# A change to a kernel

A Trainium2 kernel in Tile for eight cores. Each change is traced through the code before it is run; then its result is given, and at the end why.

## The inputs

From the reference program:

~~~python
D_MODEL = 1024
BATCH = 1
SEQ = 512
DEPTH = 2
CHUNK = 64
N_META = 16
D_FF = 4 * D_MODEL
EPS = 1e-5
CONV_DIM = D_MODEL // 2
CONV_WIDTH = 31
POOL_DIM = D_MODEL // 2
POOL_WINDOWS = (2, 4, 8, 16)
POOL_GROUP = POOL_DIM // len(POOL_WINDOWS)
EVEN_IN = 2 * CONV_DIM + POOL_DIM
EVEN_MIX = CONV_DIM + POOL_DIM
GLA_HEADS = 4
GLA_DK = D_MODEL // 2
GLA_DV = D_MODEL
GLA_HK = GLA_DK // GLA_HEADS
GLA_HV = GLA_DV // GLA_HEADS
GLA_GATE_RANK = 16
GLA_GATE_NORM = 16.0
ODD_IN = 2 * GLA_DK + 2 * GLA_DV + GLA_GATE_RANK
N_EVEN = (DEPTH + 1) // 2
N_ODD = DEPTH // 2
kernel_name = "hybrid_conv_pool_gla_trunk"
_drawn_inputs = setup_float32
def setup_float32(seed: int = 0) -> dict:
    key = jax.random.key(0)
    ks = jax.random.split(key, 21)
    f32 = jnp.float32
    nrm = lambda k, shape, scale: jax.random.normal(k, shape, f32) * scale
    return {
        "x": nrm(ks[0], (BATCH, SEQ, D_MODEL), 1.0),
        "meta_tokens": nrm(ks[1], (N_META, D_MODEL), 1.0),
        "mix_norm_g": 1.0 + nrm(ks[2], (DEPTH, D_MODEL), 0.02),
        "ffn_norm_g": 1.0 + nrm(ks[3], (DEPTH, D_MODEL), 0.02),
        "ffn_w1": nrm(ks[4], (DEPTH, D_MODEL, D_FF), D_MODEL ** -0.5),
        "ffn_w2": nrm(ks[5], (DEPTH, D_FF, D_MODEL), D_FF ** -0.5),
        "cp_w_in": nrm(ks[6], (N_EVEN, D_MODEL, EVEN_IN), D_MODEL ** -0.5),
        "cp_conv_w": nrm(ks[7], (N_EVEN, CONV_WIDTH, CONV_DIM), CONV_WIDTH ** -0.5),
        "cp_conv_b": nrm(ks[8], (N_EVEN, CONV_DIM), 0.02),
        "cp_ln_g": 1.0 + nrm(ks[9], (N_EVEN, CONV_DIM), 0.02),
        "cp_ln_b": nrm(ks[10], (N_EVEN, CONV_DIM), 0.02),
        "cp_pool_w": nrm(ks[11], (N_EVEN, len(POOL_WINDOWS), POOL_GROUP, POOL_GROUP), POOL_GROUP ** -0.5),
        "cp_pool_scale": 1.0 + nrm(ks[12], (N_EVEN, POOL_DIM), 0.02),
        "cp_w_out": nrm(ks[13], (N_EVEN, EVEN_MIX, D_MODEL), EVEN_MIX ** -0.5),
        "gla_w_in": nrm(ks[14], (N_ODD, D_MODEL, ODD_IN), D_MODEL ** -0.5),
        "gla_gate_w2": nrm(ks[15], (N_ODD, GLA_GATE_RANK, GLA_DK), GLA_GATE_RANK ** -0.5),
        "gla_gate_b": nrm(ks[16], (N_ODD, GLA_DK), 0.02),
        "gla_head_g": 1.0 + nrm(ks[17], (N_ODD, GLA_HV), 0.02),
        "gla_w_out": nrm(ks[18], (N_ODD, GLA_DV, D_MODEL), GLA_DV ** -0.5),
        "final_norm_g": 1.0 + nrm(ks[19], (D_MODEL,), 0.02),
    }
def setup_float32(seed=0):
    import zlib
    import numpy as np
    out = dict(_drawn_inputs(seed))
    spreads = {}
    factors = {'cp_conv_b': 3.287,
     'cp_ln_g': 5.285,
     'cp_ln_b': 5.55,
     'cp_pool_scale': 4.45,
     'gla_gate_b': 8.0,
     'gla_head_g': 31.512,
     'final_norm_g': 8.083,
     'ffn_norm_g': 4.63}
    for name, (base, spread) in spreads.items():
        noise = np.random.default_rng([zlib.crc32(name.encode()), seed]).standard_normal(out[name].shape)
        drawn = base * np.exp(spread * noise) if base else spread * noise
        out[name] = __import__('jax').numpy.asarray(drawn.astype(out[name].dtype))
    for name, factor in factors.items():
        out[name] = (out[name] * factor).astype(out[name].dtype)
    return out
def setup_inputs():
    return {k: jnp.asarray(v).astype(jnp.bfloat16) for k, v in setup_float32(0).items()}
~~~

## The kernel

This version passes the check below. Parts that the changes do not touch are left out, as marked.

~~~python
from contextlib import ExitStack
import numpy as np
import ml_dtypes
from concourse import mybir, bass
A = mybir.ActivationFunctionType
O = mybir.AluOpType
BF = mybir.dt.bfloat16
F32 = mybir.dt.float32
G8 = [list(range(8))]
EPS = 1e-5
KT = 8
TA, TB = 34, 32
# ... lines 13 to 17 left out
def _consts():
    eye = np.eye(128, dtype=np.float32)
    ones = np.ones((128, 128), np.float32)
    mean512 = ones / 512
    t = np.arange(128)
    later = ((t[:, None] > t[None, :]) & (t[:, None] // 64 == t[None, :] // 64)).astype(np.float32)
    ind = (t[:, None] // 64 == np.arange(2)[None, :]).astype(np.float32)
    half = (t[:, None] % 64 == np.arange(64)[None, :]).astype(np.float32)
    shared = np.concatenate([eye, ones, later, ind, half, mean512], axis=1).astype(ml_dtypes.bfloat16)
    place = np.zeros((8, 128, 294), np.float32)
    inv = np.zeros((8, 4, 2, 34), np.float32)
    for c in range(8):
        off = max(34 * c - 46, 0)
        for i in range(64):
            tok = 34 * c - 30 + i
            rows = []
            if tok >= 16:
                rows.append((tok - 16 - off, i, 128 + i - 30))
            elif tok >= 0:
                rows.append((tok, 196 + i, 260 + i - 30))
            rows.append((64 + i, 64 + i, 162 + i - 30))
# ... lines 39 to 42 left out
        for g, w in enumerate(WINDOWS):
            inv[c, g, 0] = 1.0 / np.minimum(34 * c + np.arange(34) + 1, w)
            inv[c, g, 1] = 1.0 / w
    return (shared, place.astype(ml_dtypes.bfloat16), inv.reshape(8, 272))
def kernel(tc, ins, outs):
    nc = tc.nc
    V, S, P, T = nc.vector, nc.scalar, nc.gpsimd, nc.tensor
    c_shared, c_place, c_inv = _consts()
    d_shared = nc.inline_tensor(c_shared, name="kshared")
    d_place = nc.inline_tensor(c_place, name="kplace")
    d_inv = nc.inline_tensor(c_inv, name="kinvcount")
    pid = nc.sync.partition_id()
    with (
        tc.block(schedule_with_timeline_sim=True),
        tc.sbuf_pool(name="w", bufs=1) as wp,
        tc.sbuf_pool(name="act", bufs=1) as ap_,
        tc.sbuf_pool(name="tmp", bufs=2) as tp,
        tc.psum_pool(name="ps", bufs=5) as pp,
        tc.psum_pool(name="pq", bufs=3) as pq,
        ExitStack() as late_stack,
        ExitStack() as s0_stack,
    ):
        s0 = s0_stack.enter_context(tc.sbuf_pool(name="s0", bufs=1))
        def ps(name="ps"):
            return pp.tile([128, 512], F32, name=name, tag="ps")
        def qs(name="qs"):
            return pq.tile([128, 512], F32, name=name, tag="qs")
        s0_order = s0_stack.enter_context(tc.manual_schedule())
        xr = s0.tile([128, 1024], BF, name="xr")
        xm = s0.tile([16, 1024], BF, name="xm")
        cw = s0.tile([128, 128], BF, name="cw")
        vr0 = s0.tile([16, 128], BF, name="vr0")
        vr = s0.tile([36, 128], BF, name="vr")
        cst = wp.tile([128, 578], BF, name="cst")
        pls = s0.tile([128, 294], BF, name="pls")
        inv = s0.tile([128, 4, 68], F32, name="inv")
        xd = ins["x"][0]
        win = s0.tile([128, KT, 1536], BF, name="win")
        wd = ins["cp_w_in"][0].rearrange("(k p) f -> p k f", p=128)
        nc.scalar.dma_start(out=cst[:], in_=d_shared[:])
        nc.scalar.dma_start(out=cw[0:124, :], in_=ins["cp_conv_w"][0].rearrange("j (m p) -> (j m) p", p=128))
        nc.scalar.dma_start(out=cw[124:128, :], in_=ins["cp_conv_b"][0].rearrange("(m p) -> m p", p=128))
        nc.scalar.dma_start(out=vr0[:], in_=ins["mix_norm_g"].rearrange("l (k p) -> (l k) p", p=128))
        S.preload_act_table_set("natural_log_exp_and_others")
        nc.sync.dma_start(out=xr[64:128, :], in_=xd[bass.ds(pid * 32 + 224, 64), :])
        off = nc.s_assert_within(34 * pid - 34 * (pid >= 1) - 12 * (pid >= 2), 0, 192)
        nc.sync.dma_start(out=xr[0:64, :], in_=xd[bass.ds(off, 64), :])
        nc.gpsimd.dma_start(out=xm[:], in_=ins["meta_tokens"][:, :])
        nc.sync.dma_start(out=pls[:], in_=d_place[bass.ds(pid, 1)].rearrange("o p f -> (o p) f"))
        nc.gpsimd.dma_start(out=vr[0:16, :], in_=ins["ffn_norm_g"].rearrange("l (k p) -> (l k) p", p=128))
        nc.gpsimd.dma_start(out=vr[16:24, :], in_=ins["final_norm_g"].rearrange("(k p) -> k p", p=128))
        for i, n in enumerate(("cp_ln_g", "cp_ln_b", "cp_pool_scale")):
            nc.gpsimd.dma_start(out=vr[24 + 4 * i:28 + 4 * i, :], in_=ins[n][0].rearrange("(k p) -> k p", p=128))
        for c0 in (0, 512, 256, 768):
            nc.sync.dma_start(out=win[:, :, c0:c0 + 256], in_=wd[:, :, c0:c0 + 256])
        nc.sync.dma_start(out=inv[:].rearrange("p g t -> p (g t)"), in_=d_inv[bass.ds(pid, 1), :].broadcast_to([128, 272]))
        for c0 in (1024, 1280):
            nc.sync.dma_start(out=win[:, :, c0:c0 + 256], in_=wd[:, :, c0:c0 + 256])
        poolw = s0.tile([128, 4, 128], BF, name="poolw")
        nc.sync.dma_start(out=poolw[:], in_=ins["cp_pool_w"][0].rearrange("g c d -> c g d"))
        wout0 = s0.tile([128, KT, 1024], BF, name="wout0")
# ... lines 104 to 110 stand in the diff
            for _ in range(n):
                T.matmul(wps[:, 0:f], lhsT=warm[:, 0:128], rhs=warm[:, 0:f], start=True, stop=True)
        w1 = [wp.tile([128, KT, 512], BF, name=f"w1_{l}") for l in range(2)]
        w2 = [wp.tile([128, 4, 1024], BF, name=f"w2_{l}") for l in range(2)]
        wq = wp.tile([128, KT, 128], BF, name="wq")
        wkv = wp.tile([128, KT, 256], BF, name="wkv")
        wg = wp.tile([128, KT, 128], BF, name="wg")
        wr = wp.tile([128, KT, 16], BF, name="wr")
        w2b = wp.tile([33, 128], BF, name="w2b")
        hgr = wp.tile([128, 1], BF, name="hgr")
        V.memset(w2b[:], 0.0)
        epsb = ap_.tile([128, 1], F32, name="epsb")
        V.memset(epsb[:], EPS)
        onesb = s0.tile([128, 68], BF, name="onesb")
        V.memset(onesb[:], 1.0)
        ident = cst[:, 0:128]
        ones = cst[:, 128:256]
        later = cst[:, 256:384]
        ind = cst[:, 384:386]
        half = cst[:, 386:450]
        mean512 = cst[:, 450:578]
        chain = []
        def load(out, in_, after=None):
            i = nc.sync.dma_start(out=out, in_=in_)
            deps = ([after] if after is not None else []) + ([chain[-2]] if len(chain) >= 2 else [])
            for d in deps:
                tc.add_manual_dep(i.ins, d.ins.name, mybir.DependencyInfo(mybir.DependencyClass.Sync, mybir.DependencyReason.DATA), reason="pace loads")
            chain.append(i)
        def load_w1(l, after=None):
            v = ins["ffn_w1"][l].rearrange("(k p) f -> p k f", p=128)
            for h in range(2):
                load(w1[l][:, 4 * h:4 * h + 4], v[:, 4 * h:4 * h + 4], after)
        def load_w2(l, after=None):
            v = ins["ffn_w2"][l].rearrange("(k p) f -> p k f", p=128)
            for h in range(2):
                load(w2[l][:, :, 512 * h:512 * h + 512], v[:, :, 512 * h:512 * h + 512], after)
        def load_gla(after=None):
            gd = ins["gla_w_in"][0].rearrange("(k p) f -> p k f", p=128)
            hp = pid // 2
            load(wr[:], gd[:, :, 3072:3088], after)
            load(w2b[0:16, :], ins["gla_gate_w2"][0][:, bass.ds(hp * 128, 128)])
            load(w2b[32:33, :], ins["gla_gate_b"][:, bass.ds(hp * 128, 128)])
            load(hgr[:], ins["gla_head_g"][0, bass.ds((pid % 2) * 128, 128)].rearrange("(p o) -> p o", o=1))
            load(wkv[:, :, 0:128], gd[:, :, bass.ds(hp * 128 + 512, 128)])
            load(wkv[:, :, 128:256], gd[:, :, bass.ds(pid * 128 + 1024, 128)])
            load(wq[:], gd[:, :, bass.ds(hp * 128, 128)])
            load(wg[:], gd[:, :, bass.ds(pid * 128 + 2048, 128)])
            god = ins["gla_w_out"][0].rearrange("(k p) f -> p k f", p=128)
            for i in range(4):
                load(wout1[:, 2 * i:2 * i + 2], god[:, 2 * i:2 * i + 2])
        load_w1(0)
        def rstd_from(out, in_, n, power, parts=128):
            l = tp.tile(list(out.shape), F32, name="lnv", tag=f"lnv{out.shape[-1]}")
            S.activation(l[:], in_, A.Ln, bias=epsb[0:parts], scale=1.0 / n)
            S.activation(out, l[:], A.Exp, scale=float(power))
        def sigmoid(out, x, shape, tag):
            e = tp.tile(shape, F32, name="sge", tag=f"sge{shape[-1]}")
            S.activation(e[:], x, A.Exp, scale=-1.0)
            l = tp.tile(shape, F32, name="sgl", tag=f"sgl{shape[-1]}")
            S.activation(l[:], e[:], A.Ln, bias=1.0)
            S.activation(out, l[:], A.Exp, scale=-1.0)
        warmup(9)
        NT1 = NTAP + 1
        sqm = s0.tile([16, 1024], BF, name="sqm", tag="t1")
        ssm = s0.tile([16, 1], F32, name="ssm")
        V.scalar_tensor_tensor(sqm[:], in0=xm[:], scalar=1.0, in1=xm[:], op0=O.mult, op1=O.mult, accum_out=ssm[:])
        pt = qs()
        ptb = pt[:].bitcast(BF)
        T.transpose(ptb[:, 0:128], cw[:], ident)
        cwT = s0.tile([128, 4, NT1], BF, name="cwT")
        V.tensor_copy(cwT[:], ptb[:, 0:128].rearrange("p (j m) -> p m j", m=4))
        v0 = ap_.tile([128, 16], F32, name="v0")
        pt2 = qs()
# ... lines 184 to 186 left out
        mixg = [v0[:, 0:8], v0[:, 8:16]]
        warmup(9)
        diag = s0.tile([128, 4, NT1, 64], BF, name="diag")
        def build_diag(e, m, j0=0, j1=NT1):
            e.tensor_tensor(diag[:, m, j0:j1], half[:, None, :].broadcast_to([128, j1 - j0, 64]),
                            cwT[:, m, j0:j1, None].broadcast_to([128, j1 - j0, 64]), op=O.mult)
        build_diag(P, 0)
        build_diag(P, 1)
        rTs = []
        for n in "ab":
            rT = ap_.tile([33, 272], BF, name=f"rT{n}")
            P.memset(rT[:], 0.0)
            P.memset(rT[32:33, :], 1.0)
            rTs.append(rT)
        sq = s0.tile([128, 1024], BF, name="sqx", tag="t0")
        ss = s0.tile([128, 1], F32, name="ss")
        rs0 = s0.tile([128, 1], F32, name="rs0")
        rsm = s0.tile([16, 1], F32, name="rsm")
        S.activation(sq[:], xr[:], A.Square, accum_out=ss[:])
        build_diag(V, 2, 0, 16)
        rstd_from(rsm[:], ssm[:], 1024, -0.5, parts=16)
        rstd_from(rs0[:], ss[:], 1024, -0.5)
        V.tensor_scalar(pls[0:16, 196:260], pls[0:16, 196:260], rsm[:], None, op0=O.mult)
        V.tensor_scalar(pls[:, 0:128], pls[:, 0:128], rs0[:], None, op0=O.mult)
        uT = s0.tile([128, KT, 128], BF, name="uT")
        res = s0.tile([128, KT, 68], F32, name="res")
        plp = [ps(f"plp{i}") for i in range(4)]
        for i in range(4):
# ... lines 215 to 218 left out
                T.matmul(o_[:, 128:162], lhsT=xm[:, k * 128:(k + 1) * 128], rhs=pls[0:16, 260:294], start=False, stop=k % 2 == 1)
            pv = plp[i][:, 0:392].rearrange("p (k t) -> p k t", k=2)
            if i % 2 == 0:
                V.tensor_tensor(uT[:, 2 * i:2 * i + 2], pv[:, :, 0:128], mixg[0][:, 2 * i:2 * i + 2, None].broadcast_to([128, 2, 128]), op=O.mult)
            else:
                for k in range(2):
                    S.mul(uT[:, 2 * i + k], pv[:, k, 0:128], mixg[0][:, 2 * i + k:2 * i + k + 1])
        for i in range(4):
            S.copy(res[:, 2 * i:2 * i + 2], plp[i][:, 0:392].rearrange("p (k t) -> p k t", k=2)[:, :, 128:196])
        build_diag(V, 2, 16)
        build_diag(V, 3, 0, 16)
        glu = s0.tile([128, 4, 128], BF, name="glu")
        def z_block(o_, col):
            for k in range(KT):
                T.matmul(o_, lhsT=win[:, k, col:col + 128], rhs=uT[:, k], start=k == 0, stop=k == KT - 1)
        for h in range(2):
            pa = ps()
            for part in range(2):
                for mm in range(2):
                    z_block(pa[:, (part * 2 + mm) * 128:(part * 2 + mm + 1) * 128], part * 512 + h * 256 + mm * 128)
            gc = tp.tile([128, 256], F32, name="gc", tag="gc")
            V.tensor_scalar(gc[:], pa[:, 256:512], -40.0, None, op0=O.max)
            if h == 0:
                build_diag(V, 3, 16)
            sg = tp.tile([128, 256], F32, name="sg", tag="sg")
            sigmoid(sg[:], gc[:], [128, 256], "glu")
            for mm in range(2):
                V.tensor_tensor(glu[:, 2 * h + mm], pa[:, mm * 128:mm * 128 + 128], sg[:, mm * 128:mm * 128 + 128], op=O.mult)
        convb = s0.tile([128, 2, 4, 34], BF, name="convb")
        cps = [qs("cps0"), qs("cps1")]
        def conv_block(m):
            for j in range(NT1):
                for q in range(2):
                    hs = slice(64 * q, 64 * q + 64)
                    o_ = cps[q][hs, m * 68:(m + 1) * 68].rearrange("p (w t) -> p w t", w=2)
                    if j < NTAP:
                        rv = glu[hs, m].rearrange("p (w t) -> p w t", w=2)[:, :, j:j + 34]
                    else:
                        rv = onesb[hs].rearrange("p (w t) -> p w t", w=2)
                    T.matmul(o_, lhsT=diag[hs, m, j], rhs=rv, start=j == 0, stop=j == NTAP, tile_position=(64 * q, 64 * q))
        conv_block(0)
        conv_block(1)
        vT = ap_.tile([128, 36], F32, name="vT")
        pt3 = qs()
        ptb3 = pt3[:].bitcast(BF)
        T.transpose(ptb3[:, 0:36], vr[:], cst[0:36, 0:36])
        S.copy(vT[:], ptb3[:, 0:36])
        ffng = [vT[:, 0:8], vT[:, 8:16]]
        fing = vT[:, 16:24]
        lng, lnb, psc = (vT[:, 24 + 4 * i:28 + 4 * i] for i in range(3))
        pin = s0.tile([128, 4, 2, 64], F32, name="pin")
        pz = ps()
        for g in range(4):
            z_block(pz[:, g * 128:(g + 1) * 128], 1024 + g * 128)
            if g % 2:
                S.copy(pin[:, g - 1:g + 1].rearrange("p g w t -> p (g w t)"), pz[:, g * 128 - 128:g * 128 + 128])
        conv_block(2)
        pss = [pin]
        for i, (n, lo) in enumerate(((1, 16), (2, 18), (4, 22), (8, 30))):
# ... lines 278 to 283 stand in the diff
                            inv[:, g].rearrange("p (w t) -> p w t", w=2), op=O.mult)
# ... lines 285 to 317 stand in the diff
        for w in range(2):
            V.tensor_tensor(cx[:, w], cx[:, w], lrs[:, w, None, :].broadcast_to([128, 4, 34]), op=O.mult)
            V.tensor_tensor(cx[:, w], cx[:, w], lnb[:, :, None].broadcast_to([128, 4, 34]), op=O.add)
            V.tensor_scalar(cl[:, w], cx[:, w], -40.0, None, op0=O.max)
        for w in range(2):
            sigmoid(sgl[:, w], cl[:, w].rearrange("p m t -> p (m t)"), [128, 136], "ln")
        for w in range(2):
            V.tensor_tensor(mixc[:, w].rearrange("p m t -> p (m t)"), cx[:, w].rearrange("p m t -> p (m t)"), sgl[:, w], op=O.mult)
        wins = ((0, TA), (2, TB))
        op = [ps("op0"), ps("op1")]
        for w, (lo, t) in enumerate(wins):
            for m in range(KT):
                for k in range(4):
                    T.matmul(op[w][:, m * t:m * t + t], lhsT=wout0[:, 4 + k, m * 128:(m + 1) * 128], rhs=mixp[:, k, w * 34 + lo:w * 34 + lo + t],
                             start=m == 0 and k == 0, stop=False)
        h1 = []
        for w, (lo, t) in enumerate(wins):
            for m in range(KT):
                for k in range(4):
                    T.matmul(op[w][:, m * t:m * t + t], lhsT=wout0[:, k, m * 128:(m + 1) * 128], rhs=mixc[:, w, k, lo:lo + t],
                             start=False, stop=m == KT - 1 and k == 3)
            hw = ap_.tile([128, KT, t], F32, name=f"h1{w}")
            c0 = w * 34 + lo
            V.tensor_tensor(hw[:], op[w][:, 0:KT * t].rearrange("p (k t) -> p k t", k=KT), res[:, :, c0:c0 + t], op=O.add)
            h1.append(hw)
        s0_stack.close()
        late = late_stack.enter_context(tc.sbuf_pool(name="late", bufs=1, reuse_waits="tile"))
        wout1 = late.tile([128, KT, 1024], BF, name="wout1")
        class Ck:
            pass
        cks = []
        for name, t, hw in (("a", TA, h1[0]), ("b", TB, h1[1])):
            c = Ck()
            c.n, c.t, c.T = name, t, 8 * t
            c.h = hw[:]
            cks.append(c)
        def stat(c, power, tag):
            sq = ap_.tile([128, KT, c.t], BF, name=f"sq{tag}{c.n}")
            S.activation(sq[:], c.h, A.Square)
            p_ = qs()
            for k in range(KT):
                T.matmul(p_[:, 0:c.t], lhsT=ones, rhs=sq[:, k], start=k == 0, stop=k == KT - 1)
            r = ap_.tile([128, c.t], F32, name=f"r{tag}{c.n}")
            rstd_from(r[:], p_[:, 0:c.t], 1024, power)
            return r
        def gather(c, src, tag):
            dst = ap_.tile([128, KT, 8 * c.t], BF, name=f"full{tag}{c.n}", tag=f"full{c.n}")
            with tc.collective(replica_groups=G8, shared_outs=[dst[:]], sems=1, stream=c.n) as cc:
                (r,) = cc.sems
                inc = cc.remote_dma_broadcast_einops(dst[:], src[:], remote_sem=r, repeat="R p k t -> S p k (R t)")
                cc.wait_inc(r, inc, acquire=[dst[:]])
            return dst
        def gather_h(c, tag, g):
            hb = ap_.tile([128, KT, c.t], BF, name=f"hb{tag}{c.n}")
            c.hb = V.tensor_tensor(hb[:], c.h, g[:, :, None].broadcast_to([128, KT, c.t]), op=O.mult)
            return gather(c, hb, tag)
        def alltoall(c, src, width, tag):
            dst = late.tile([128, 8, width], BF, name=f"rx{tag}{c.n}", tag=f"rx{c.n}")
            with tc.collective(replica_groups=G8, shared_outs=[dst[:]], sems=1, stream=c.n) as cc:
                (r,) = cc.sems
# ... lines 378 to 503 stand in the diff
            for hd in range(4):
                for i in range(2):
                    T.matmul(pst[:, hd * c.t:(hd + 1) * c.t], lhsT=ones, rhs=osq[:, 2 * hd + i], start=i == 0, stop=i == 1)
            orr = ap_.tile([128, 4 * c.t], F32, name=f"orr{c.n}")
# ... lines 508 to 518 stand in the diff
                    T.matmul(p_[:, m * c.t:(m + 1) * c.t], lhsT=wout1[:, k, m * 128:(m + 1) * 128], rhs=onf[:, k], start=k == 0, stop=k == KT - 1)
            h3 = ap_.tile([128, KT, c.t], F32, name=f"h3{c.n}")
            V.tensor_tensor(h3[:], p_[:, 0:KT * c.t].rearrange("p (k t) -> p k t", k=KT), c.h, op=O.add)
            c.h = h3[:]
# ... lines 523 to 536 stand in the diff
                T.transpose(pb[0:c.t, k * 128:(k + 1) * 128], t2[:, k], ident)
            fo = ap_.tile([c.t, 1024], BF, name=f"fo{c.n}")
            S.copy(fo[:], pb[0:c.t, :])
            fin = late.tile([c.t, 8, 1024], BF, name=f"fin{c.n}")
            with tc.collective(replica_groups=G8, shared_outs=[fin[:]], sems=1, stream=c.n) as cc:
                (rr,) = cc.sems
                inc = cc.remote_dma_broadcast_einops(fin[:], fo[:], remote_sem=rr, repeat="R p f -> S p R f")
                cc.wait_inc(rr, inc, acquire=[fin[:]])
            if c.n == "a":
                nc.sync.dma_start(out=od[0:18, :], in_=fin[16:34, 0, :])
# ... lines 547 to 549 stand in the diff
~~~

## The check

Each version is built for the chip and then run in the instruction-level simulator with its race detector on. The run must end, and the outputs must be finite and agree with the reference within bounds. A version can fail by a data race, a semaphore race, a deadlock, NaN or inf, wrong values, a read of memory that it has not written, or a refusal by the build. The simulator fills memory that was never written with NaN and refuses most reads of bytes that still belong to an earlier tile. Tile gives a tile its slot at its first write; tiles of one tag take their slots in the order in which the code first writes them, while other ready work may be reordered; a deadlock over slots is found when the kernel is built.

## Change 1, to the kernel above

~~~diff
--- before.py
+++ after.py
@@ -104,7 +104,7 @@
         wod = ins["cp_w_out"][0].rearrange("(k p) f -> p k f", p=128)
         for i in (2, 3, 0, 1):
             nc.sync.dma_start(out=wout0[:, 2 * i:2 * i + 2], in_=wod[:, 2 * i:2 * i + 2])
-        warm = s0.tile([128, 512], BF, name="warm")
+        warm = wp.tile([128, 512], BF, name="warm")
         V.memset(warm[:], 0.0)
         wps = ps("wps")
         def warmup(n, f=512):
@@ -278,6 +278,20 @@
             nw = s0.tile([128, 4, 2, 64], F32, name=f"psum{i}", tag=f"t{i % 4}")
             V.tensor_tensor(nw[:, i:4, :, lo:64], pss[-1][:, i:4, :, lo:64], pss[-1][:, i:4, :, lo - n:64 - n], op=O.add)
             pss.append(nw)
+        conv_block(3)
+        for w in range(2):
+            for q, cp in enumerate((V.tensor_copy, S.copy)):
+                hs = slice(64 * q, 64 * q + 64)
+                cp(convb[hs, w], cps[q][hs, 0:272].rearrange("p (m w t) -> p w m t", m=4, w=2)[:, w])
+        st = qs("st")
+        for w in range(2):
+            for m in range(4):
+                T.matmul(st[:, w * 34:w * 34 + 34], lhsT=mean512, rhs=convb[:, w, m], start=m == 0, stop=m == 3)
+        cx = s0.tile([128, 2, 4, 34], F32, name="cx")
+        cxq = s0.tile([128, 2, 4, 34], BF, name="cxq")
+        for w in range(2):
+            V.tensor_tensor(cx[:, w], convb[:, w], st[:, None, w * 34:w * 34 + 34].broadcast_to([128, 4, 34]), op=O.subtract)
+            S.activation(cxq[:, w], cx[:, w], A.Square)
         pm = s0.tile([128, 4, 68], F32, name="pm")
         for g in range(4):
             V.tensor_tensor(pm[:, g].rearrange("p (w t) -> p w t", w=2), pss[g + 1][:, g, :, 30:64],
@@ -285,33 +299,19 @@
         pmb = s0.tile([128, 4, 68], BF, name="pmb")
         V.tensor_tensor(pmb[:].rearrange("p g (w t) -> p g w t", w=2), pm[:].rearrange("p g (w t) -> p g w t", w=2),
                         pin[:, :, :, 30:64], op=O.subtract)
-        conv_block(3)
+        lrs = s0.tile([128, 2, 34], F32, name="lrs")
+        st2 = qs("st2")
+        for w in range(2):
+            for m in range(4):
+                T.matmul(st2[:, w * 34:w * 34 + 34], lhsT=mean512, rhs=cxq[:, w, m], start=m == 0, stop=m == 3)
+            rstd_from(lrs[:, w], st2[:, w * 34:w * 34 + 34], 1, -0.5)
+        for w in range(2):
+            V.tensor_tensor(cx[:, w], cx[:, w], lng[:, :, None].broadcast_to([128, 4, 34]), op=O.mult)
         pw = qs("pw")
         for g in range(4):
             T.matmul(pw[:, g * 68:(g + 1) * 68], lhsT=poolw[:, g], rhs=pmb[:, g], start=True, stop=True)
         mixp = s0.tile([128, 4, 68], BF, name="mixp")
         V.tensor_tensor(mixp[:], pw[:, 0:272].rearrange("p (g t) -> p g t", g=4), psc[:, :, None].broadcast_to([128, 4, 68]), op=O.mult)
-        for w in range(2):
-            for q, cp in enumerate((V.tensor_copy, S.copy)):
-                hs = slice(64 * q, 64 * q + 64)
-                cp(convb[hs, w], cps[q][hs, 0:272].rearrange("p (m w t) -> p w m t", m=4, w=2)[:, w])
-        st = qs("st")
-        for w in range(2):
-            for m in range(4):
-                T.matmul(st[:, w * 34:w * 34 + 34], lhsT=mean512, rhs=convb[:, w, m], start=m == 0, stop=m == 3)
-        cx = s0.tile([128, 2, 4, 34], F32, name="cx")
-        cxq = s0.tile([128, 2, 4, 34], BF, name="cxq")
-        for w in range(2):
-            V.tensor_tensor(cx[:, w], convb[:, w], st[:, None, w * 34:w * 34 + 34].broadcast_to([128, 4, 34]), op=O.subtract)
-            S.activation(cxq[:, w], cx[:, w], A.Square)
-        lrs = s0.tile([128, 2, 34], F32, name="lrs")
-        st2 = qs("st2")
-        for w in range(2):
-            for m in range(4):
-                T.matmul(st2[:, w * 34:w * 34 + 34], lhsT=mean512, rhs=cxq[:, w, m], start=m == 0, stop=m == 3)
-            rstd_from(lrs[:, w], st2[:, w * 34:w * 34 + 34], 1, -0.5)
-        for w in range(2):
-            V.tensor_tensor(cx[:, w], cx[:, w], lng[:, :, None].broadcast_to([128, 4, 34]), op=O.mult)
         cl = s0.tile([128, 2, 4, 34], F32, name="cl")
         sgl = s0.tile([128, 2, 136], F32, name="sgl0")
         mixc = s0.tile([128, 2, 4, 34], BF, name="mixc")
@@ -378,126 +378,143 @@
                 inc = cc.remote_dma_broadcast_einops(dst[:], src[:], remote_sem=r, rearrange="R p S f -> S p R f")
                 cc.wait_inc(r, inc, acquire=[dst[:]])
             return dst
-        def ffn(c, l, full):
-            hid = late.tile([128, 4, c.T], BF, name=f"hid{l}{c.n}", tag=f"hid{c.n}")
+        late_stack.enter_context(tc.manual_schedule(engines={mybir.EngineType.PE, mybir.EngineType.Activation, mybir.EngineType.DVE}))
+        def keepwarm(n):
+            wp_ = qs("wps2")
+            for _ in range(n):
+                T.matmul(wp_[:], lhsT=warm[:, 0:128], rhs=warm[:], start=True, stop=True)
+        def ffn_up(c, l):
+            c.hid = late.tile([128, 4, c.T], BF, name=f"hid{l}{c.n}", tag=f"hid{c.n}")
+            c.y = late.tile([128, 8, KT, c.t], BF, name=f"y{l}{c.n}", tag=f"y{c.n}")
             for m in range(4):
                 p_ = ps()
                 for k in range(KT):
-                    T.matmul(p_[:, 0:c.T], lhsT=w1[l][:, k, m * 128:(m + 1) * 128], rhs=full[:, k], start=k == 0, stop=k == KT - 1)
+                    T.matmul(p_[:, 0:c.T], lhsT=w1[l][:, k, m * 128:(m + 1) * 128], rhs=c.full[:, k], start=k == 0, stop=k == KT - 1)
                 rl = tp.tile([128, 272], BF, name="rl", tag="rl")
                 S.activation(rl[:, 0:c.T], p_[:, 0:c.T], A.Relu)
-                V.tensor_tensor(hid[:, m], rl[:, 0:c.T], rl[:, 0:c.T], op=O.mult)
-            y = late.tile([128, 8, KT, c.t], BF, name=f"y{l}{c.n}", tag=f"y{c.n}")
-            for m in range(KT):
+                V.tensor_tensor(c.hid[:, m], rl[:, 0:c.T], rl[:, 0:c.T], op=O.mult)
+        def ffn_down(c, l, ms):
+            for m in ms:
                 p_ = ps()
                 for f in range(4):
-                    T.matmul(p_[:, 0:c.T], lhsT=w2[l][:, f, m * 128:(m + 1) * 128], rhs=hid[:, f], start=f == 0, stop=f == 3)
+                    T.matmul(p_[:, 0:c.T], lhsT=w2[l][:, f, m * 128:(m + 1) * 128], rhs=c.hid[:, f], start=f == 0, stop=f == 3)
                 pv = p_[:, 0:c.T].rearrange("p (s t) -> p s t", s=8)
                 if m % 2:
-                    S.copy(y[:, :, m], pv)
+                    S.copy(c.y[:, :, m], pv)
                 else:
-                    V.tensor_copy(y[:, :, m], pv)
-            return y
-        def ffn_end(c, l, y, r2):
+                    V.tensor_copy(c.y[:, :, m], pv)
+        def send_y(c, l):
+            c.rx = alltoall(c, c.y[:].rearrange("p s k t -> p s (k t)"), KT * c.t, f"y{l}")
+        def ffn_sum(c, l):
             w = KT * c.t
-            rx = alltoall(c, y[:].rearrange("p s k t -> p s (k t)"), w, f"y{l}")
             p_ = qs()
             for r in range(8):
-                T.matmul(p_[:, 0:w], lhsT=ident, rhs=rx[:, r], start=r == 0, stop=r == 7)
+                T.matmul(p_[:, 0:w], lhsT=ident, rhs=c.rx[:, r], start=r == 0, stop=r == 7)
             h = ap_.tile([128, KT, c.t], F32, name=f"h{l}{c.n}")
-            V.tensor_tensor(h[:], p_[:, 0:w].rearrange("p (k t) -> p k t", k=KT), r2[:, None, :].broadcast_to([128, KT, c.t]), op=O.mult)
+            V.tensor_tensor(h[:], p_[:, 0:w].rearrange("p (k t) -> p k t", k=KT), c.r2[:, None, :].broadcast_to([128, KT, c.t]), op=O.mult)
             V.tensor_tensor(h[:], h[:], c.h, op=O.add)
             c.h = h[:]
-        def normed(c, tag):
-            r = stat(c, -0.5, tag)
-            u = ap_.tile([128, KT, c.t], BF, name=f"u{tag}{c.n}")
-            hg = ap_.tile([128, KT, c.t], F32, name=f"hg{tag}{c.n}")
-            V.tensor_tensor(hg[:], c.h, mixg[1][:, :, None].broadcast_to([128, KT, c.t]), op=O.mult)
-            V.tensor_tensor(u[:], hg[:], r[:, None, :].broadcast_to([128, KT, c.t]), op=O.mult)
+            c.sq = ap_.tile([128, KT, c.t], BF, name=f"sqn{l}{c.n}")
+            S.activation(c.sq[:], c.h, A.Square)
+            c.hg = ap_.tile([128, KT, c.t], F32, name=f"hgn{l}{c.n}")
+            g = fing if l else mixg[1]
+            V.tensor_tensor(c.hg[:], c.h, g[:, :, None].broadcast_to([128, KT, c.t]), op=O.mult)
+        def normed(c, l):
+            p_ = qs()
+            for k in range(KT):
+                T.matmul(p_[:, 0:c.t], lhsT=ones, rhs=c.sq[:, k], start=k == 0, stop=k == KT - 1)
+            r = ap_.tile([128, c.t], F32, name=f"rn{l}{c.n}")
+            rstd_from(r[:], p_[:, 0:c.t], 1024, -0.5)
+            u = ap_.tile([128, KT, c.t], BF, name=f"u{l}{c.n}")
+            V.tensor_tensor(u[:], c.hg[:], r[:, None, :].broadcast_to([128, KT, c.t]), op=O.mult)
             return u
-        for c in cks:
-            c.full = gather_h(c, "h1", ffng[0])
-            c.r2 = stat(c, -1.0, "f0")
-        load_w2(0, cks[1].hb)
-        load_gla()
-        load_w1(1)
-        load_w2(1)
-        for c in cks:
-            c.y = ffn(c, 0, c.full)
-            ffn_end(c, 0, c.y, c.r2)
-            c.u = normed(c, "g")
-            c.full = gather(c, c.u, "u")
-        state = None
-        hgf = ap_.tile([128, 1], F32, name="hgf")
-        V.tensor_copy(hgf[:], hgr[:])
-        for c in cks:
-            u = c.full
-            tiles = [(0, 16), (16, 128), (144, 128)] if c.n == "a" else [(0, 128), (128, 128)]
+        state = [None]
+        def gla_gate(c):
+            c.tiles = [(0, 16), (16, 128), (144, 128)] if c.n == "a" else [(0, 128), (128, 128)]
             pr = qs()
             for k in range(KT):
-                T.matmul(pr[0:16, 0:c.T], lhsT=wr[:, k], rhs=u[:, k], start=k == 0, stop=k == KT - 1)
-            rT = rTs["ab".index(c.n)]
-            V.tensor_copy(rT[0:16, 0:c.T], pr[0:16, 0:c.T])
-            pqq = ps()
-            for k in range(KT):
-                T.matmul(pqq[:, 0:c.T], lhsT=wq[:, k], rhs=u[:, k], start=k == 0, stop=k == KT - 1)
-            qT = ap_.tile([128, 272], BF, name=f"qT{c.n}")
-            S.mul(qT[:, 0:c.T], pqq[:, 0:c.T], 128.0 ** -0.5)
-            msg = ap_.tile([128, 8, 2, c.t], BF, name=f"msg{c.n}")
-            po = ps("po")
-            for (t0, tn) in tiles:
-                pla = qs()
-                T.matmul(pla[0:tn, 0:128], lhsT=rT[:, t0:t0 + tn], rhs=w2b[:], start=True, stop=True)
-                mn = tp.tile([128, 128], F32, name="mn", tag="mn")
-                V.tensor_scalar(mn[0:tn], pla[0:tn, 0:128], 0.0, None, op0=O.min)
-                ax = tp.tile([128, 128], F32, name="ax", tag="ax")
-                S.activation(ax[0:tn], pla[0:tn, 0:128], A.Abs)
-                S.activation(ax[0:tn], ax[0:tn], A.Exp, scale=-1.0)
-                S.activation(ax[0:tn], ax[0:tn], A.Ln, bias=1.0)
-                la = tp.tile([128, 128], BF, name="la", tag="la")
-                V.tensor_tensor(la[0:tn], mn[0:tn], ax[0:tn], op=O.subtract)
-                pd = qs()
-                T.matmul(pd[0:tn, 0:128], lhsT=later[0:tn, 0:tn], rhs=la[0:tn], start=True, stop=True)
-                nch = max(tn // 64, 1)
-                T.matmul(pd[:, 128:128 + nch], lhsT=la[0:tn], rhs=ind[0:tn, 0:nch], start=True, stop=True)
-                dec = tp.tile([128, 128], F32, name="dec", tag="dec")
-                S.activation(dec[0:tn], pd[0:tn, 0:128], A.Exp, scale=1.0 / 16)
-                et = tp.tile([128, 2], F32, name="et", tag="et")
-                S.activation(et[:, 0:nch], pd[:, 128:128 + nch], A.Exp, scale=1.0 / 16)
-                pkv = ps()
-                for k in range(KT):
-                    T.matmul(pkv[0:tn, 0:256], lhsT=u[:, k, t0:t0 + tn], rhs=wkv[:, k], start=k == 0, stop=k == KT - 1)
-                kd = tp.tile([128, 128], BF, name="kd", tag="kd")
-                V.tensor_tensor(kd[0:tn], pkv[0:tn, 0:128], dec[0:tn], op=O.mult)
-                vv = tp.tile([128, 128], BF, name="vv", tag="vv")
-                S.copy(vv[0:tn], pkv[0:tn, 128:256])
-                for i in range(nch):
-                    cn = min(tn, 64)
-                    psv = qs()
-                    T.matmul(psv[:, 0:128], lhsT=kd[i * 64:i * 64 + cn], rhs=vv[i * 64:i * 64 + cn], start=True, stop=True)
-                    ns = ap_.tile([128, 128], F32, name=f"state{c.n}{t0}{i}")
-                    if state is None:
-                        V.tensor_copy(ns[:], psv[:, 0:128])
-                    else:
-                        V.scalar_tensor_tensor(ns[:], in0=state[:], scalar=et[:, i:i + 1], in1=psv[:, 0:128], op0=O.mult, op1=O.add)
-                    state = ns
-                    sb = tp.tile([128, 128], BF, name="sb", tag="sb")
-                    S.copy(sb[:], ns[:])
-                    a0 = t0 + i * 64
-                    T.matmul(po[:, a0:a0 + cn], lhsT=sb[:], rhs=qT[:, a0:a0 + cn], start=True, stop=True)
-            V.tensor_copy(msg[:, :, 0], po[:, 0:c.T].rearrange("p (s t) -> p s t", s=8))
+                T.matmul(pr[0:16, 0:c.T], lhsT=wr[:, k], rhs=c.full[:, k], start=k == 0, stop=k == KT - 1)
+            c.rT = rTs["ab".index(c.n)]
+            V.tensor_copy(c.rT[0:16, 0:c.T], pr[0:16, 0:c.T])
+        def gla_loga(c):
+            n = 128 * len(c.tiles)
+            pla = qs()
+            for i, (t0, tn) in enumerate(c.tiles):
+                T.matmul(pla[:, i * 128:(i + 1) * 128], lhsT=c.rT[:, t0:t0 + 128], rhs=w2b[:], start=True, stop=True)
+            mn = tp.tile([128, 384], F32, name="mn", tag="mn")
+            ax = tp.tile([128, 384], F32, name="ax", tag="ax")
+            c.la = late.tile([128, 384], BF, name=f"la{c.n}")
+            S.activation(ax[:, 0:n], pla[:, 0:n], A.Abs)
+            V.tensor_scalar(mn[:, 0:n], pla[:, 0:n], 0.0, None, op0=O.min)
+            S.activation(ax[:, 0:n], ax[:, 0:n], A.Exp, scale=-1.0)
+            S.activation(ax[:, 0:n], ax[:, 0:n], A.Ln, bias=1.0)
+            V.tensor_tensor(c.la[:, 0:n], mn[:, 0:n], ax[:, 0:n], op=O.subtract)
+        def gla_decay(c):
+            nt = len(c.tiles)
+            n = 128 * nt
+            pd = qs()
+            for i, (t0, tn) in enumerate(c.tiles):
+                T.matmul(pd[:, i * 128:(i + 1) * 128], lhsT=later[0:tn], rhs=c.la[0:tn, i * 128:(i + 1) * 128], start=True, stop=True)
+                T.matmul(pd[:, n + 2 * i:n + 2 * i + 2], lhsT=c.la[0:tn, i * 128:(i + 1) * 128], rhs=ind[0:tn], start=True, stop=True)
+            dec = late.tile([128, 390], F32, name=f"dec{c.n}")
+            S.activation(dec[:, 0:n + 2 * nt], pd[:, 0:n + 2 * nt], A.Exp, scale=1.0 / 16)
+            c.dec, c.et = dec, dec[:, n:n + 2 * nt]
+        def gla_kv(c, i):
+            t0, tn = c.tiles[i]
+            c.pkv = getattr(c, "pkv", []) + [ps()]
+            for k in range(KT):
+                T.matmul(c.pkv[i][0:tn, 0:256], lhsT=c.full[:, k, t0:t0 + tn], rhs=wkv[:, k], start=k == 0, stop=k == KT - 1)
+        def gla_kv_end(c, i):
+            t0, tn = c.tiles[i]
+            kd = ap_.tile([128, 128], BF, name=f"kd{c.n}{i}")
+            V.tensor_tensor(kd[0:tn], c.pkv[i][0:tn, 0:128], c.dec[0:tn, i * 128:(i + 1) * 128], op=O.mult)
+            vv = ap_.tile([128, 128], BF, name=f"vv{c.n}{i}")
+            S.copy(vv[0:tn], c.pkv[i][0:tn, 128:256])
+            c.kd = getattr(c, "kd", []) + [(kd, vv)]
+        def gla_q(c):
+            p_ = ps()
+            for k in range(KT):
+                T.matmul(p_[:, 0:c.T], lhsT=wq[:, k], rhs=c.full[:, k], start=k == 0, stop=k == KT - 1)
+            c.qT = ap_.tile([128, 272], BF, name=f"qT{c.n}")
+            S.mul(c.qT[:, 0:c.T], p_[:, 0:c.T], 128.0 ** -0.5)
+        def gla_g(c):
+            c.msg = ap_.tile([128, 8, 2, c.t], BF, name=f"msg{c.n}")
             pg = ps()
             for k in range(KT):
-                T.matmul(pg[:, 0:c.T], lhsT=wg[:, k], rhs=u[:, k], start=k == 0, stop=k == KT - 1)
+                T.matmul(pg[:, 0:c.T], lhsT=wg[:, k], rhs=c.full[:, k], start=k == 0, stop=k == KT - 1)
             gcl = tp.tile([128, 272], F32, name="gcl", tag="gcl")
             V.tensor_scalar(gcl[:, 0:c.T], pg[:, 0:c.T], -40.0, None, op0=O.max)
             gs = tp.tile([128, 272], F32, name="gs", tag="gs")
             sigmoid(gs[:, 0:c.T], gcl[:, 0:c.T], [128, c.T], f"gg{c.n}")
-            V.scalar_tensor_tensor(msg[:, :, 1], in0=pg[:, 0:c.T].rearrange("p (s t) -> p s t", s=8), scalar=hgf[:],
+            V.scalar_tensor_tensor(c.msg[:, :, 1], in0=gcl[:, 0:c.T].rearrange("p (s t) -> p s t", s=8), scalar=hgf[:],
                                    in1=gs[:, 0:c.T].rearrange("p (s t) -> p s t", s=8), op0=O.mult, op1=O.mult)
-            c.msg = msg
-            rx = alltoall(c, msg[:].rearrange("p s w t -> p s (w t)"), 2 * c.t, "o")
-            rv = rx[:].rearrange("p r (w t) -> p r w t", w=2)
+        def gla_steps(c):
+            steps = [(i, j) for i, (t0, tn) in enumerate(c.tiles) for j in range(max(tn // 64, 1))]
+            banks = []
+            for s_, (i, j) in enumerate(steps):
+                if s_ % 4 == 0:
+                    banks.append(qs("psv"))
+                cn = min(c.tiles[i][1], 64)
+                kd, vv = c.kd[i]
+                T.matmul(banks[-1][:, (s_ % 4) * 128:(s_ % 4 + 1) * 128], lhsT=kd[j * 64:j * 64 + cn], rhs=vv[j * 64:j * 64 + cn], start=True, stop=True)
+            po = ps("po")
+            for s_, (i, j) in enumerate(steps):
+                t0, tn = c.tiles[i]
+                src = banks[s_ // 4][:, (s_ % 4) * 128:(s_ % 4 + 1) * 128]
+                ns = late.tile([128, 128], F32, name=f"state{c.n}{s_}")
+                if state[0] is None:
+                    V.tensor_copy(ns[:], src)
+                else:
+                    V.scalar_tensor_tensor(ns[:], in0=state[0][:], scalar=c.et[:, 2 * i + j:2 * i + j + 1], in1=src, op0=O.mult, op1=O.add)
+                state[0] = ns
+                sb = late.tile([128, 128], BF, name=f"sb{c.n}{s_}")
+                S.copy(sb[:], ns[:])
+                a0, cn = t0 + j * 64, min(tn, 64)
+                T.matmul(po[:, a0:a0 + cn], lhsT=sb[:], rhs=c.qT[:, a0:a0 + cn], start=True, stop=True)
+            V.tensor_copy(c.msg[:, :, 0], po[:, 0:c.T].rearrange("p (s t) -> p s t", s=8))
+            c.rx = alltoall(c, c.msg[:].rearrange("p s w t -> p s (w t)"), 2 * c.t, "o")
+        def gla_norm(c):
+            rv = c.rx[:].rearrange("p r (w t) -> p r w t", w=2)
             osq = ap_.tile([128, 8, c.t], BF, name=f"osq{c.n}")
             S.activation(osq[:], rv[:, :, 0], A.Square)
             pst = qs()
@@ -508,11 +525,12 @@
             rstd_from(orr[:], pst[:, 0:4 * c.t], 256, -0.5)
             og = ap_.tile([128, 8, c.t], F32, name=f"og{c.n}")
             V.tensor_tensor(og[:], rv[:, :, 0], rv[:, :, 1], op=O.mult)
-            on = ap_.tile([128, 4, 2, c.t], BF, name=f"on{c.n}")
+            c.on = ap_.tile([128, 4, 2, c.t], BF, name=f"on{c.n}")
             for i in range(2):
-                V.tensor_tensor(on[:, :, i], og[:].rearrange("p (h i) t -> p h i t", i=2)[:, :, i],
+                V.tensor_tensor(c.on[:, :, i], og[:].rearrange("p (h i) t -> p h i t", i=2)[:, :, i],
                                 orr[:].rearrange("p (h t) -> p h t", h=4), op=O.mult)
-            onf = on[:].rearrange("p h i t -> p (h i) t")
+        def gla_out(c):
+            onf = c.on[:].rearrange("p h i t -> p (h i) t")
             p_ = ps()
             for m in range(KT):
                 for k in range(KT):
@@ -523,14 +541,8 @@
             c.full = gather_h(c, "h3", ffng[1])
             c.r2 = stat(c, -1.0, "f1")
         od = outs[0][0]
-        for c in cks:
-            y = ffn(c, 1, c.full)
-            ffn_end(c, 1, y, c.r2)
-            r = stat(c, -0.5, "fin")
-            t1 = ap_.tile([128, KT, c.t], F32, name=f"t1{c.n}")
-            V.tensor_tensor(t1[:], c.h, r[:, None, :].broadcast_to([128, KT, c.t]), op=O.mult)
-            t2 = ap_.tile([128, KT, c.t], BF, name=f"t2{c.n}")
-            V.tensor_tensor(t2[:], t1[:], fing[:, :, None].broadcast_to([128, KT, c.t]), op=O.mult)
+        def final(c):
+            t2 = normed(c, 1)
             p_ = ps()
             pb = p_[:].bitcast(BF)
             for k in range(KT):
@@ -547,3 +559,66 @@
                 nc.scalar.dma_start(out=od[18:256, :].rearrange("(r t) d -> t r d", t=34), in_=fin[:, 1:8, :])
             else:
                 nc.sync.dma_start(out=od[256:512, :].rearrange("(r t) d -> t r d", t=32), in_=fin[:])
+        ca, cb = cks
+        for c in cks:
+            c.full = gather_h(c, "h1", ffng[0])
+        for c in cks:
+            c.r2 = stat(c, -1.0, "f0")
+        load_w2(0, cb.hb)
+        load_gla()
+        load_w1(1)
+        load_w2(1)
+        keepwarm(4)
+        hgf = ap_.tile([128, 1], F32, name="hgf")
+        ffn_up(ca, 0)
+        ffn_down(ca, 0, range(8))
+        send_y(ca, 0)
+        ffn_up(cb, 0)
+        V.tensor_copy(hgf[:], hgr[:])
+        ffn_sum(ca, 0)
+        ffn_down(cb, 0, range(4))
+        ca.full = gather(ca, normed(ca, 0), "u")
+        ffn_down(cb, 0, range(4, 8))
+        send_y(cb, 0)
+        keepwarm(4)
+        gla_gate(ca)
+        gla_kv(ca, 0)
+        gla_loga(ca)
+        gla_kv(ca, 1)
+        ffn_sum(cb, 0)
+        gla_kv(ca, 2)
+        gla_decay(ca)
+        for i in range(3):
+            gla_kv_end(ca, i)
+        cb.full = gather(cb, normed(cb, 0), "u")
+        gla_q(ca)
+        gla_g(ca)
+        gla_steps(ca)
+        keepwarm(2)
+        gla_gate(cb)
+        gla_kv(cb, 0)
+        gla_loga(cb)
+        gla_kv(cb, 1)
+        gla_decay(cb)
+        for i in range(2):
+            gla_kv_end(cb, i)
+        gla_q(cb)
+        gla_norm(ca)
+        gla_g(cb)
+        gla_out(ca)
+        gla_steps(cb)
+        keepwarm(4)
+        ffn_up(ca, 1)
+        gla_norm(cb)
+        gla_out(cb)
+        ffn_down(ca, 1, range(8))
+        send_y(ca, 1)
+        ffn_up(cb, 1)
+        ffn_sum(ca, 1)
+        ffn_down(cb, 1, range(4))
+        final(ca)
+        ffn_down(cb, 1, range(4, 8))
+        send_y(cb, 1)
+        keepwarm(8)
+        ffn_sum(cb, 1)
+        final(cb)
~~~

### Trace

1. The diff in order.
   - Hunk 1: `warm` moves from pool `s0` to `wp`.
   - Hunks 2 and 3: `conv_block(3)`, the `convb` copies, `st`, `cx` and `cxq` move before `pm`; `st2`, `lrs` and the `lng` multiply move before `pw` (tag `qs`).
   - Hunk 4: a second `manual_schedule` for PE, Activation and DVE; `keepwarm`; `ffn` is split into up, down, send and sum; the GLA loop is split into `gla_*`, with `pla`, `pd` and `psv` packed several tiles to a bank, and `la`, `dec`, `state`, `sb` in `late`, `kd`, `vv` in `ap_`.
   - Hunks 5 and 6: `gla_norm` is cut from `gla_out`; `final` uses `normed(c, 1)`.
   - Hunk 7: the explicit call order.

2. `warm`: is it readable by `keepwarm` after `s0_stack.close()`? `V.memset(warm[:], 0.0)` fills all 512 columns, and `wp` stays open to the end. `wps2` is written with `start=True` and never read. Closed.

3. Do the `qs` slots (3) suffice in the moved block? `cps0` and `cps1` hold two; `pt3` held the third and is freed by `S.copy(vT...)`. `st` takes that one. The V and S copies into `convb` free `cps0` and `cps1`, and these precede `st2` and `pw` in code. The PE order is conv 2, conv 3, `st`, `st2`, `pw`. `st` waits for `convb`, whose copies wait only for conv 3; conv 3 needs `diag` m=3, built on V long before. `st2` waits for `cxq` on S, which waits for `cx` on V. V reaches `pm`, `pmb` and the `lng` multiply without waiting for `pw`; `mixp` comes last. No cycle. The in-place multiply of `cx` follows the Square read of it, a tracked write-after-read.

4. Values of that block: `cx` is multiplied by `lng` after `cxq` is taken, as before. `pm` reads `pss[g+1]`, all in tags t0 to t3 with no later reuse. The two `st2` groups are consecutive, not interleaved, so the Trainium skill's PSUM rule about a second `first_mm` clearing an open group's bits is not touched. Closed.

5. Space, in bytes per partition with 32-byte padding.
   - `w`: 1184+1024+16384+16384+2048+4096+2048+256+256+32 = 43712.
   - `tmp`: lnv tags 1376, sigmoid tags 5312, `gc`, `sg`, `rl`, `mn`, `ax`, `gcl`, `gs` 7840; 14528 doubled is 29056.
   - `act`: common 3488, stream a 22720, stream b 21024; 47232.
   - `s0`: `win` 24576, `diag` 16384, `wout0` 16384, tags t0 to t3 8192, the rest 22784; 88320.
   - `late`: `wout1` 16384, `rx` 8448, `hid` 4224, `y` 8448, `fin` 32768, `la` 1536, `dec` 3136, states 4608, `sb` 2304; 81856, below `s0`.
   - Sum with `s0`: 208320 against about 208 KiB. It fits by about 4500. The small omitted segments show no tile that is used elsewhere without a definition.

6. `gla_loga`: does `c.rT[:, t0:t0 + 128]` leave written bytes? Stream a has t0 = 0, 16, 144, ending at 272; b ends at 256. The whole 272 columns were cleared by `P.memset`, row 32 set to 1, and rows 0 to 15 written to `c.T`. For tile 0, rows 16 to 127 hold other tokens, finite and unused, since later reads are `c.la[0:tn]`. `pla` has 384 columns, within one 512-column bank, and M = 128 fills all partitions before Abs and min read them.

7. `gla_decay`: for tile 0, `later[0:16]` gives K=16, M=128, so partitions 16 to 127 are written, with zeros. The totals sit at columns 384 to 389 (a) or 256 to 259 (b). `ind[0:16]` has a zero second column; Exp gives 1, unused. So `dec[:, 0:390]` is wholly defined. Every group in `pd` is a single matmul, so clearing bits loses nothing.

8. `gla_steps`: stream a has steps (0,0),(1,0),(1,1),(2,0),(2,1). Bank 0 takes steps 0 to 3, bank 1 step 4. `et` indices are 0, 2, 3, 4, 5; for (1,1) that is the second column of tile 1, matching `ind`. `po` ranges start at 0, 16, 80, 144, 208, the last ending at 272. Step 0 of a copies into the state; b continues from `state[0]`. The `scalar_tensor_tensor` has one PSUM tensor, `src`; the state and scalar are SBUF. Both `kd[64:128]` and `vv[64:128]` start at partition 64. Legal.

9. PSUM slots in the long order: do `gla_kv(ca, 0..2)` starve tag `ps`? They hold three of five; between them come only `qs` users (`gla_loga`, `ffn_sum`, `gla_decay`), each evacuated in its own call. `gla_kv_end` releases all three before `gla_q`, `gla_g` and `po`. Two `psv` banks of three `qs` are held, with no other `qs` write until they are drained. Closed.

10. Fixed order on three engines against collectives: can PE wait for something behind it? `ffn_sum(ca, 0)` waits for `send_y(ca, 0)`, whose `c.y` copies stand earlier on V and S. `gla_gate(ca)` waits for the gather after `normed(ca, 0)`, earlier. `gla_norm(ca)` follows `gla_steps(ca)`. `final(ca)` puts an output DMA on the Activation queue, waiting for `fin`; every core has supplied its `fo` before that point, so no core waits for a later part of a peer. All cores run one order.

11. `V.tensor_copy(hgf[:], hgr[:])` sits mid-stream on V. `hgr` is loaded behind `wr` and two `w2b` loads, paced by `chain[-2]` and by `cb.hb`, all issued earlier on V. No loop back to `hgf`. `wout1` needs `s0`'s release on its own bytes and the loads paced ahead of it.

12. Reused slots: `fulla` gets "u" after `ffn_up(ca, 0)` and "h3" after `gla_g(ca)`. `rxa` gets "o" after `ffn_sum(ca, 0)` and "y1" after `gla_norm(ca)`. `ya` is refilled after its first exchange was consumed. Attributes: `c.r2` of f0 is read by `ffn_sum(c, 0)` before `gla_out` replaces it; `c.hid` and `c.y` are read before being rebound.

13. Arithmetic: `normed(c, 1)` is h·g·rstd with `fing`, only in another order than before. The gate uses clamped `gcl` in place of `pg`; it differs only below −40, where silu is about zero. Both `c.sq` and `c.hg` are written in `ffn_sum` before `normed`.

14. No fault survives. The riskiest new access is `gla_decay`'s read of full-height `pd` for the 16-token tile, closed by `lhsT=later[0:tn]` with its 128 columns; the next is the space sum, closed at 208320 bytes. The forecast is that the run ends with agreeing outputs, with residual doubt about slot order across the manual schedule.

Verdict before the run: it passes the check (chance of passing: 83 in 100).

### Result

The version failed with a data race.

~~~text
concourse.bass_interp.WorkerRaceCondition: Worker process crashed during simulation: 1 (exit code 1), 2 (exit code 1), 3 (exit code 1), 4 (exit code 1), 5 (exit code 1), 6 (exit code 1), 7 (exit code 1), 8 (exit code 1)
Worker 1 raised bass_rust.PsumBankConflict: PSUM bank conflict (core 0): PE WRITE(psv_1352) and the earlier PE WRITE(psv_1352) both use PSUM bank 6, partitions 0-31, and nothing orders them: the earlier instruction is PE instruction #1576 and engine PE is only synchronized with PE instructions through #1524. PSUM collision: two Tensor Engine matmuls from different row tiles (stationary operands at SBUF partitions 0 and 64, tiling mode 64x128) write the same PSUM bank quadrant (partitions 0-127 and 0-127) without ordering. The PE array runs different row tiles of one tiling mode concurrently; o [cut]
Prior Instruction I-1354 :  PE Matmult wait:S[Activation_88]>=68 out=[dt.float32@psv_1352_set+128:[[512, 128], [1, 128]]] in=[dt.bfloat16@vva1_1296_set:[[128, 64], [1, 128]], dt.bfloat16@kda1_1294_set:[[128, 64], [1, 128]]] start_tensor_calc=True stop_tensor_calc=True tile_size=(64, 128) tile_position=(0, 0) ldweights=False  layer=timed_kernel
Current Instruction I-1355 :  PE Matmult out=[dt.float32@psv_1352_set+256:[[512, 128], [1, 128]]] in=[dt.bfloat16@vva1_1296_set+8192:[[128, 64], [1, 128]], dt.bfloat16@kda1_1294_set+8192:[[128, 64], [1, 128]]] start_tensor_calc=True stop_tensor_calc=True tile_size=(64, 128) tile_position=(64, 0) ldweights=False  update:S[PE_88]+=3 layer=timed_kernel
Prior Instruction Traceback:
File "kernel.py", line 596, in kernel
gla_steps(ca)
File "kernel.py", line 499, in gla_steps
T.matmul(banks[-1][:, (s_ % 4) * 128:(s_ % 4 + 1) * 128], lhsT=kd[j * 64:j * 64 + cn], rhs=vv[j * 64:j * 64 + cn], start=True, stop=True)
~~~

## Trying a fix

The message says that two PE writes of `psv_1352`, at columns 128 and 256, use PSUM bank 6 with no ordering; its explanation is cut. The stationary operands start at partitions 0 and 64, mode 64x128. Recounted: in `gla_steps(ca)`, steps 1 and 2 are (1,0) and (1,1), so `kd[0:64]` and `kd[64:128]` are two row tiles, which may run concurrently. Change 1 packed them with `banks.append(qs("psv"))` once per four steps; before, every step had its own `psv`. Disjoint columns do not help, as the Trainium skill's PSUM page states. The repair must give each row tile its own bank: `j` picks it and `i` picks the columns. One bank per step would take five tiles from three slots, so the last two would wait for the reads of the first two. `conv_block` already splits by `q`; `pla`, `pd` and `po` start every operand at partition 0.

~~~diff
--- before.py
+++ after.py
@@ -491,15 +491,13 @@
         def gla_steps(c):
             steps = [(i, j) for i, (t0, tn) in enumerate(c.tiles) for j in range(max(tn // 64, 1))]
-            banks = []
-            for s_, (i, j) in enumerate(steps):
-                if s_ % 4 == 0:
-                    banks.append(qs("psv"))
+            banks = [qs("psv") for _ in range(2)]
+            for i, j in steps:
                 cn = min(c.tiles[i][1], 64)
                 kd, vv = c.kd[i]
-                T.matmul(banks[-1][:, (s_ % 4) * 128:(s_ % 4 + 1) * 128], lhsT=kd[j * 64:j * 64 + cn], rhs=vv[j * 64:j * 64 + cn], start=True, stop=True)
+                T.matmul(banks[j][:, i * 128:(i + 1) * 128], lhsT=kd[j * 64:j * 64 + cn], rhs=vv[j * 64:j * 64 + cn], start=True, stop=True)
             po = ps("po")
             for s_, (i, j) in enumerate(steps):
                 t0, tn = c.tiles[i]
-                src = banks[s_ // 4][:, (s_ % 4) * 128:(s_ % 4 + 1) * 128]
+                src = banks[j][:, i * 128:(i + 1) * 128]
                 ns = late.tile([128, 128], F32, name=f"state{c.n}{s_}")
                 if state[0] is None:
~~~

Bank 0 receives only operands that start at partition 0, bank 1 only those at 64. Stream a uses at most 384 of 512 columns, and the 16-row step 0 shared a bank with step 1 without a report. Both streams now hold two of three `qs` slots; stream b held one. Their previous tenants are read earlier in the fixed order, so no deadlock should follow. SBUF is unchanged. The main doubt is a later fault in the part not yet simulated. Chance of passing: 84 in 100.

The patched version passed the check.

The run confirms that a bank per row tile, with two `qs` slots held in each stream, passes; the patched version was not run on a chip. The patch cures the fault and keeps the packing; it gives up stream b's single `psv` bank. One wording in the cause needs correcting: "Disjoint columns do not help, as the Trainium skill's PSUM page states". The page names disjoint columns for two different engines; for row tiles it names bank and quadrant, so columns make no difference there either. The sentence "The repair must give each row tile its own bank" is also too strict: a wait between the matmuls of different row tiles would satisfy the rule too.

## Why change 1 failed

The deciding rule is in the Trainium skill's PSUM page: different row tiles of one tiling mode may run at once and must not write one bank quadrant together, and software must order them. In the removed code each step had its own `psv = qs()`, so no two steps wrote one live `psv` tile. The fault can show on a chip too: for such writes the page measured error 1004 from four fp32 columns per matmul, and these write 128.

The trace in hindsight. Step 8 reached the spot and closed it: "Both `kd[64:128]` and `vv[64:128]` start at partition 64. Legal." It checked each matmul alone and listed "Bank 0 takes steps 0 to 3" without asking which row tile each step used. Its own list gives rows 0, 0, 64, 0 in that bank, so the changes of row tile, into (1,1) and out of it to (2,0), were visible. Stream b, with rows 0, 64, 0, 64 in one bank, was open to the same fault.

`conv_block` showed the convention: `tile_position=(64 * q, 64 * q)` goes with `cps[q]`, one bank per row tile. Step 1 did list `psv` among the tiles packed into a bank, but no step asked what the separate banks had protected.

Step 14 ranked the `pd` read as the riskiest access; the packing of `psv` was. Step 11's "all issued earlier on V" is loose: `cb.hb` is on V, but `load` issues its transfers through `nc.sync.dma_start`. The run of the patched version bears out the slot counts of step 9, which with two banks hold for stream b as well.

To carry over. When a change packs matmul outputs that had a bank each into one PSUM bank, write beside each matmul the start partition of its stationary operand; where two of them use different row tiles of one tiling mode, such as 0 and 64 with 64 rows, their outputs share a 32-partition quadrant and nothing orders them, they need different banks, or a wait or an explicit drain between them.
